# A change to a kernel

A Trainium2 kernel in raw Bass. Each change is traced through the code before it is run; then its result is given, and at the end why.

## The inputs

From the reference program:

~~~python
D_MODEL = 1024
BATCH = 1
SEQ = 256
DEPTH = 2
DEC_BATCH = 8
DEC_SEQ = 4
PAST_LEN = 1024
PAGE_SIZE = 128
N_EVEN = (DEPTH + 1) // 2
N_ODD = DEPTH // 2
HD_A = 64
D_A = D_MODEL // 2
H_A = D_A // HD_A
MOBA_BLOCK = 256
MOBA_TOPK = 3
Q_CHUNK = 16
N_BUCKETS = 32
MAX_DISTANCE = 128
C_CONV = D_MODEL // 2
CONV_W = 31
D_IN_EVEN = 3 * D_A + 2 * C_CONV
D_MIX_EVEN = D_A + C_CONV
D_GM = D_MODEL
GM_CHUNK = 128
G_C = 8
CG = D_GM // G_C
N_MEM = 256
H_X = 4
HD_X = D_MODEL // H_X
N_EXPERTS = 16
N_GROUPS = 4
EPG = N_EXPERTS // N_GROUPS
TOP_K = 2
D_FF = 512
ALPHA = (2 * DEPTH) ** 0.25
BETA = (8 * DEPTH) ** -0.25
LN_EPS = 1e-5
kernel_name = 'hybrid_moba_conv_gmlp_moe_decoder_step'
~~~

The reference program's inputs, by name, type and shape:

~~~text
x_prompt: float32 [1, 256, 1024]
x_sample: float32 [8, 4, 1024]
cache_k: float32 [1, 80, 128, 8, 64]
cache_v: float32 [1, 80, 128, 8, 64]
state_conv: float32 [1, 8, 30, 512]
cache_mem_k: float32 [2, 8, 256, 4, 256]
cache_mem_v: float32 [2, 8, 256, 4, 256]
page_table: int32 [8, 8]
mem_prompt: float32 [1, 256, 1024]
rel_bias: float32 [32, 8]
w_in_even: float32 [1, 1024, 2560]
conv_w: float32 [1, 31, 512]
conv_b: float32 [1, 512]
conv_ln_g: float32 [1, 512]
conv_ln_b: float32 [1, 512]
w_out_even: float32 [1, 1024, 1024]
w_in_odd: float32 [1, 1024, 2048]
sgu_ln_g: float32 [1, 1024]
sgu_ln_b: float32 [1, 1024]
sgu_w: float32 [1, 8, 128, 128]
sgu_b: float32 [1, 8, 128]
w_out_odd: float32 [1, 1024, 1024]
w_xq: float32 [2, 1024, 1024]
w_xkv: float32 [2, 1024, 2048]
w_xo: float32 [2, 1024, 1024]
w_router: float32 [1024, 16]
router_bias: float32 [16]
w_exp_gate: float32 [2, 16, 1024, 512]
w_exp_up: float32 [2, 16, 1024, 512]
w_exp_down: float32 [2, 16, 512, 1024]
ln_g: float32 [2, 3, 1024]
ln_b: float32 [2, 3, 1024]
~~~

## The kernel

This version passes the check below. Parts that the changes do not touch are left out, as marked.

~~~python
from contextlib import ExitStack
import numpy as np
import concourse.bass as bass
from concourse import mybir
ALU = mybir.AluOpType
ACT = mybir.ActivationFunctionType
X = mybir.AxisListType.X
F32 = mybir.dt.float32
I32 = mybir.dt.int32
BF16 = mybir.dt.bfloat16
P = 128
D = 1024
SEQ = 256
DB, DS = 8, 4
NTOK = SEQ + DB * DS
S0 = SEQ
DEPTH = 2
# ... lines 18 to 22 left out
NB_BUCKET, MAXDIST = 32, 128
NMEM, HX, HDX = 256, 4, 256
NE, NG, EPG, DFF = 16, 4, 4, 512
FT = D // P
ALPHA = (2 * DEPTH) ** 0.25
EPS = 1e-5
NEG = -1e30
MOBA = 256
SLOTS, EXTRA, CYCLE = 6, 5, 9
# ... lines 32 to 38 stand in the diff
NCONST = 536
CAP = 32
# ... lines 41 to 50 left out
def bucket(n):
    n = np.maximum(n, 0)
    half = NB_BUCKET // 2
# ... lines 54 to 111 left out
def tile_order():
    t = []
    def add(stage, n, owners):
        t.extend((stage, i, owners[i % len(owners)]) for i in range(n))
# ... lines 116 to 153 left out
    t.append(("mv0", 0, "s"))
    add("cvar", 1, "v")
    t.append(("mv0", 1, "s"))
# ... lines 157 to 168 stand in the diff
        t.append((f"mv{l}", 2, "s"))
        add(f"var{3 * l}", 1, "v")
        t.append((f"mv{l}", 3, "s"))
        add(f"xq{l}", 8, "vs")
# ... lines 173 to 195 left out
        if l + 1 < DEPTH:
            t += [(f"mk{l + 1}", 0, "s"), (f"mk{l + 1}", 1, "s")]
            t += [(f"mk{l + 1}", 2, "s"), (f"mk{l + 1}", 3, "s")]
# ... lines 199 to 204 stand in the diff
def build(nc, x_prompt, x_sample, cache_k, cache_v, state_conv, cache_mem_k, cache_mem_v, page_table,
          mem_prompt, rel_bias, w_in_even, conv_w, conv_b, conv_ln_g, conv_ln_b, w_out_even, w_in_odd,
          sgu_ln_g, sgu_ln_b, sgu_w, sgu_b, w_out_odd, w_xq, w_xkv, w_xo, w_router, router_bias,
# ... lines 208 to 211 left out
    UIDX = {u: i for i, u in enumerate(units)}
# ... lines 213 to 221 left out
    with ExitStack() as ctx:
        def sb(name, shape, dt=F32):
            return ctx.enter_context(nc.sbuf_tensor(name, shape, dt))
        def sem(name):
            return ctx.enter_context(nc.semaphore(name))
# ... lines 227 to 230 left out
        mixT, qT, xT = (tokens(n * FT * NTOK, FT) for n in range(3))
        rs, std = (acts[:, (3 * FT + n) * NTOK:(3 * FT + n + 1) * NTOK] for n in range(2))
# ... lines 233 to 235 left out
        ones_d = sb("ones_d", [P, P])
        parT = sb("parT", [P, FT, 14])
# ... lines 238 to 245 left out
        psS = ctx.enter_context(nc.psum_tensor("psS", [P, 2, 512], F32))
        psN = ctx.enter_context(nc.psum_tensor("psN", [P, 512], F32))
        psV = ctx.enter_context(nc.psum_tensor("psV", [P, 512], F32))
        def view(off, *shape):
            n = int(np.prod(shape))
            v = arena[:, off:off + n]
            if len(shape) == 2:
                return v.rearrange("p (a b) -> p a b", b=shape[1])
            if len(shape) == 3:
                return v.rearrange("p (a b c) -> p a b c", b=shape[1], c=shape[2])
            return v
        def flat(t, a, b):
            return t.rearrange("p f m -> p (f m)")[:, 0:a * b].rearrange("p (a b) -> p a b", b=b)
        ident = cst[:, C_ID:C_ID + P]
# ... lines 260 to 264 left out
        BIAS = view(4096, 8, 384)
# ... lines 266 to 275 left out
        vtok = view(13624, 3, 512)
        SBIAS = view(15160, 1024)
        OBIAS = view(16184, 2, 32)
        PTP = view(16248, 2, 384)
# ... lines 280 to 295 left out
        PX = view(8192, 8, 256)
        XPT = view(10240, 2, 512)
# ... lines 298 to 319 left out
        STATS = view(11848, 3, 2, 6)
        MV = view(11884, 3, 2)
        VE, SD, RS, NM = (view(11890 + 3 * i, 3) for i in range(4))
# ... lines 323 to 342 left out
        XR = work[:, 896:1152]
# ... lines 344 to 350 stand in the diff
        WBD = arena[0:32, 14848:15104].rearrange("p (g t) -> p g t", g=8)
        WMT = view(10784, 8, 128)
        rows_of = [P, P, DB * DS]
        def dram(name, *shape):
            return nc.dram_tensor(name, shape, F32, kind="Internal").ap()
        by_slot = dram("by_slot", NROW, D)
        unit_in = [sem(f"unit_in{i}") for i in range(SLOTS + EXTRA)]
        values_used = sem("values_used")
        acc_full = sem("acc_full")
        emptied = {"v": sem("emptied_by_dve"), "s": sem("emptied_by_act")}
# ... lines 361 to 371 left out
        dve_step = sem("dve_step")
# ... lines 373 to 384 left out
        squared = sem("squared")
# ... lines 386 to 389 left out
        squares_summed = sem("squares_summed")
        sq_c = sem("conv_squared")
# ... lines 392 to 402 stand in the diff
        ranks_ready = sem("ranks_ready")
# ... lines 404 to 423 left out
        sd_ready = sem("token_sd_ready")
        norm_ready = sem("token_norm_ready")
        normed = sem("token_normed")
        ln_rows = sem("final_gain_in")
# ... lines 428 to 434 left out
        act_step = sem("act_step")
# ... lines 436 to 460 left out
        mixed = sem("mixed")
# ... lines 462 to 472 left out
        def ACC(stage, i):
            return acc[:, TIDX[stage, i] % NACC, :]
        def full(eng, stage, i):
            eng.wait_ge(acc_full, FILLED[TIDX[stage, i] + 1])
# ... lines 477 to 479 left out
        def bank_free(pe, stage, i):
            n = TIDX[stage, i] - NACC
            while n >= 0 and OWNER[n] == "-":
                n -= NACC
            if n >= 0:
                pe.wait_ge(*emptied_by(n))
        def evacuated(eng, stage, i):
            eng.wait_ge(*emptied_by(TIDX[stage, i]))
# ... lines 488 to 514 left out
        def slot(u):
            return place(PLACE[u])
        GAMMA, BETA = (slot(UIDX["moe", DEPTH - 1, 3 * NE - 6])[:, 1024 * n:1024 * n + 1024] for n in range(2))
        free_a, free_b = slot(UIDX["moe", DEPTH - 1, 0]), slot(UIDX["moe", DEPTH - 1, 1])
        ROWS_A, ROWS_B = (s[:, 0:3072].rearrange("p (t d) -> p t d", t=3) for s in (free_a, free_b))
        KEPT = free_a[:, 3072:4096]
        LATE = free_b[:, 3648:3648 + 3 * HELD].rearrange("p (t m) -> p t m", t=3)
        LATE_T = free_b[0:HELD, 3072:3072 + NTOK]
        Z = [acc[:, 2:4, :], psS[:, :, :], acc[:, 0:2, :]]
        Z_ROWS = [z.rearrange("p h d -> p (h d)") for z in Z]
        LATE_PSUM = acc[0:HELD, 0, 0:NTOK]
        fill_w, fill_x = cst[0:CAP, 0:64].bitcast(BF16), cst[0:CAP, 0:256].bitcast(BF16)
        GONE, FLOOR, EPS_Z = PICK.rearrange("p t e -> p (t e)")[:, 0:6 * KEEP].rearrange("p (c a) -> p c a", a=6), KEY[:, 0:1], KEY[:, 1:2]
        LANDED = []
        total = [0] * (SLOTS + EXTRA)
        for n, k in enumerate(units):
            total[PLACE[n]] += 16 * (8 if k[0] in "KV" else 4 if k[0][:3] == "mem" else 1)
# ... lines 532 to 543 stand in the diff
            return 8 * turn_of(nth)
        READER = {("in_even", 0): ("q", 3), ("in_even", 1): ("k", 3), ("in_even", 2): ("v", 2),
                  ("in_even", 4): ("g", 3), ("in_even", 3): ("a", 3)}
        for g in range(2):
# ... lines 548 to 554 stand in the diff
                    READER["memK", l, g, h] = (f"xkt{l}", 16 * g + 8 * h + 7)
            for n in range(2):
                READER["out", l, n] = (f"o{l}", 4 * n + 3)
                READER["xq", l, n] = (f"xq{l}", 4 * n + 3)
                READER["xo", l, n] = (f"xo{l}", 4 * n + 3)
                READER["xkv", l, n] = (f"mk{l}", 2 * n + 1)
                READER["xkv", l, 2 + n] = (f"mv{l}", 2 * n + 1)
# ... lines 562 to 582 left out
        def _(sp):
# ... lines 584 to 588 left out
            def load(u, dst8):
                kind = units[u]
                s = unit_in[PLACE[u]]
                if kind[0] in "KV":
                    cache = cache_k if kind[0] == "K" else cache_v
                    _, g, c = kind
# ... lines 595 to 672 left out
        def _(pe):
            def mm(out, lhsT, rhs, first, last):
                return pe.matmul(out, lhsT, rhs, start=first, stop=last)
            def project(stage, u, rhs, j0, ready=None, cols=NTOK, order=tuple(range(8))):
                W = slot(u).rearrange("p (k n) -> p k n", k=8)
                arrived(pe, u)
                for j in range(4):
                    bank_free(pe, stage, j0 + j)
                    for k in order:
                        if ready and j == 0:
                            ready(k)
                        last = mm(ACC(stage, j0 + j)[:, 0:cols], W[:, k, P * j:P * j + P], rhs[:, k, :],
                                  k == order[0], k == order[-1])
                    last.then_inc(acc_full, 1)
            def mean_tile(stage, zz, w1, n, ready):
# ... lines 688 to 691 left out
                last.then_inc(acc_full, 1)
            def mean_of(stage, source, tiles):
                bank_free(pe, stage, 0)
                m = ACC(stage, 0)[:, 0:NTOK]
                pe.wait_ge(tiles_summed, sums_to(source) + 6)
# ... lines 697 to 715 stand in the diff
            pe.wait_ge(in_const, 16)
            pe.wait_ge(in_x, 32)
            for i in range(8):
                bank_free(pe, "x", i)
                for t in range(3):
                    n = P if t < 2 else 32
                    last = pe.transpose(ACC("x", i)[:, P * t:P * t + n], xtok[0:n, t, P * i:P * i + P], ident[0:n, 0:n])
                last.then_inc(acc_full, 1)
# ... lines 724 to 729 left out
            for t in range(2):
# ... lines 731 to 733 left out
                last.then_inc(acc_full, 1)
# ... lines 735 to 738 left out
            last.then_inc(acc_full, 1)
# ... lines 740 to 927 left out
            def memory_key_rows(l, i):
# ... lines 929 to 934 left out
                last.then_inc(acc_full, 1)
            def token_sums(l):
                nth = 3 * l + 1
                pe.wait_ge(router_weights, l + 1)
                mm(SHIFT, ones_d[:, :], wrt_b[:, :], True, True)
                for t, r in enumerate(rows_of):
                    for k in range(8):
                        if t == 0:
                            if k < 6:
                                pe.wait_ge(centered, 3 * turn_of(nth) + k // 2 + 1)
                            else:
                                evacuated(pe, f"mean{nth}", 0)
                        mm(LOGITS[0:r, NE * t:NE * t + NE], zT[:, k, P * t:P * t + r], wrt_g[:, k, :], k == 0, k == 7)
                pe.wait_ge(squares_summed, square_sums_to(f"xo{l}") + 4)
                for t, r in enumerate(rows_of):
                    last = mm(TOKEN_VAR[0:r, t:t + 1], mixT[:, 0, P * t:P * t + r], ones_d[:, 0:1], True, True)
                last.then_inc(router_full, 1)
            def cross(l):
# ... lines 953 to 959 stand in the diff
                            lambda k: pe.wait_ge(x_ready, xr(3 * l) + k + 1))
                for h in range(4):
                    evacuated(pe, f"xq{l}", 2 * h), evacuated(pe, f"xq{l}", 2 * h + 1)
                    bank_free(pe, f"xs{l}", h)
# ... lines 964 to 967 left out
                    last.then_inc(acc_full, 1)
                def turn_keys(i):
# ... lines 970 to 973 left out
                    for b4 in range(4):
# ... lines 975 to 980 left out
                        last.then_inc(acc_full, 1)
# ... lines 982 to 1104 left out
            def experts(l):
# ... lines 1106 to 1174 left out
                Wg, Wu, _ = matrices(0)
# ... lines 1176 to 1191 left out
                if l + 1 < DEPTH:
                    memory_keys(l + 1, (2, 3))
                    memory_values(l + 1, (0, 1))
                    for f in range(8):
# ... lines 1196 to 1200 left out
                        last.then_inc(acc_full, 1)
                else:
# ... lines 1203 to 1205 left out
                    for t, r in enumerate(rows_of):
# ... lines 1207 to 1209 left out
                        for half in range(2):
                            last = mm(Z[t][0:r, half, :], LATE_T[:, P * t:P * t + r], KEPT[0:HELD, 512 * half:512 * half + 512], False, True)
                        last.then_inc(z_ready, 1)
            for l in range(DEPTH):
# ... lines 1214 to 1264 stand in the diff
                                lambda k: pe.wait_ge(cv_ready, k - 3) if k >= 4 else evacuated(pe, "pvt1", 0),
                                order=(4, 5, 6, 7, 0, 1, 2, 3))
                cross(l)
                experts(l)
        def evac(eng, who, stage, n, body):
            for i in owned(who, stage, n):
                full(eng, stage, i)
                body(i, ACC(stage, i)).then_inc(emptied[who], 1)
# ... lines 1273 to 1280 left out
        def common(eng, who):
            copy, scale = copier(eng, who), scaler(eng, who)
            def rows(i):
                return P if i < 2 else 32
# ... lines 1285 to 1301 left out
            return dict(
# ... lines 1303 to 1318 left out
                mv=lambda l: evac(eng, who, f"mv{l}", 4, lambda i, a: copy(
                    mvtok[l][:, i % 2, 512 * (i // 2):512 * (i // 2) + 512], a)),
                memT=lambda l: evac(eng, who, f"memT{l}", 4, lambda i, a: copy(
                    memT[l][:, 2 * i:2 * i + 2, :], a.rearrange("p (f m) -> p f m", f=2))),
                xq=lambda l: evac(eng, who, f"xq{l}", 8, lambda i, a: scale(qT[:, i, :], a[:, 0:NTOK], HDX ** -0.5)),
                xkt=xkt,
# ... lines 1325 to 1332 stand in the diff
            full(eng, f"pvt{g}", 0)
            a = ACC(f"pvt{g}", 0).rearrange("p (f b c) -> p f b c", f=4, b=4)
            for f in range(4):
                for r in range(2):
                    rr = slice(64 * r, 64 * r + 64)
                    h = 2 * f + r
                    ins = copy(mixT[rr, f, S0 + 16 * g:S0 + 16 * g + 16].rearrange("p (b q) -> p b q", b=4),
                               a[rr, f, :, 4 * h:4 * h + 4])
            ins.then_inc(emptied[who], 1)
        def ptpo(eng, who, table, l=None):
            copy = copier(eng, who)
            for s, i in table:
# ... lines 1345 to 1349 left out
                if s == "pt":
                    if i >= 2:
                        full(eng, "po", i // 2 - 1)
                    ins = copy(PTP[:, i % 2, :], a[:, 0:384])
                elif s == "po":
                    ins = copy(mixT[:, i, 0:SEQ], a[:, 0:SEQ])
                elif s == "xpt":
                    if i >= 2:
                        full(eng, f"xpo{l}", i - 2)
                    ins = copy(XPT[:, i % 2, :], a)
                else:
                    ins = copy(mixT[:, 2 * i:2 * i + 2, 0:SEQ], a.rearrange("p (f q) -> p f q", f=2))
                ins.then_inc(emptied[who], 1)
        @block.vector
        def _(dve):
            steps = [0]
            def link(ins):
                steps[0] += 1
                ins.then_inc(dve_step, 1)
                dve.wait_ge(dve_step, steps[0])
            taps = [(w, f, part) for w in range(CW) for f in range(3) for part in range(2)]
            def conv_taps(n):
                for _ in range(min(n, len(taps) - done[0])):
# ... lines 1373 to 1376 left out
                    if w:
                        dve.wait_ge(conv_step, done[0] - 5)
                        ins = dve.scalar_tensor_tensor(out=y, in0=u, scalar=tap, in1=y, op0=ALU.mult, op1=ALU.add)
# ... lines 1380 to 1494 left out
            def center(stage, zz, n, done, step):
                full(dve, stage, 0)
                m = ACC(stage, 0)[:, 0:NTOK].unsqueeze(1).to_broadcast([P, step, NTOK])
                for c in range(0, n, step):
                    ins = dve.tensor_tensor(zz[:, c:c + step, :], zz[:, c:c + step, :], m, ALU.subtract)
                    ins.then_inc(done if c + step < n else emptied["v"], 1)
            def rstd(stage, signal_std, count):
                full(dve, stage, 0)
                dve.tensor_scalar(rs[:, :], ACC(stage, 0)[:, 0:NTOK], EPS, None, ALU.add)\
                    .then_inc(emptied["v"], 1)
                dve.wait_ge(signal_std, count)
                link(dve.reciprocal(rs[:, :], std[:, :]))
            dve.wait_ge(conv_pool, 2 * CW - 1)
            center("cmean", mixT[:, 4:8, :], 4, None, 4)
            rstd("cvar", std_c, 1)
            for f in range(4):
                dve.tensor_tensor(mixT[:, 4 + f, :], mixT[:, 4 + f, :], rs[:, :], ALU.mult).then_inc(scl_c, 1)
            def add_tile(source, tiles, i):
                evacuated(dve, source, i)
                if i > 1:
                    dve.wait_ge(tiles_summed, sums_to(source) + i - 1)
# ... lines 1516 to 1530 stand in the diff
                    dve.scalar_tensor_tensor(out=zT[:, i, :], in0=xT[:, i, :], scalar=ALPHA, in1=ACC(stage, i)[:, 0:NTOK],
                                             op0=ALU.mult, op1=ALU.add).then_inc(emptied["v"], 1)
                    if 1 <= i <= 6:
                        add_tile(stage, zT, i)
            def scale_tiles(nth, by):
                for f in range(8):
                    dve.scalar_tensor_tensor(out=zT[:, f, :], in0=zT[:, f, :], scalar=parT[:, f, nth:nth + 1],
                                             in1=by, op0=ALU.mult, op1=ALU.mult).then_inc(scaled, 1)
            def router_operands(l):
                nth = 3 * l + 1
# ... lines 1541 to 1545 left out
            def router_scores(l):
# ... lines 1547 to 1550 left out
                dve.tensor_scalar(VE[0:32, 2:3], TOKEN_VAR[0:32, 2:3], EPS, None, ALU.add).then_inc(router_var, 1)
# ... lines 1552 to 1557 left out
                dve.tensor_tensor(LG[:, 0:32].rearrange("p (t e) -> p t e", t=2), LOGITS[:, 0:32].rearrange("p (t e) -> p t e", t=2),
                                  RS[:, 0:2].unsqueeze(2).to_broadcast([P, 2, NE]), ALU.mult)
                link(dve.tensor_scalar(LG[0:32, 32:48], LOGITS[0:32, 32:48], RS[0:32, 2:3], None, ALU.mult))
                dve.scalar_tensor_tensor(out=LG.rearrange("p (t e) -> p t e", t=3),
                                         in0=SHIFT.unsqueeze(1).to_broadcast([P, 3, NE]), scalar=float(D),
# ... lines 1563 to 1584 stand in the diff
                        full(dve, "mix", g)
                        a = ACC("mix", g)
                        dve.tensor_tensor(mixT[:, g, 0:SEQ].rearrange("p (n t) -> p n t", n=2),
                                          a[:, 0:SEQ].rearrange("p (n t) -> p n t", n=2),
                                          BSG[:, g, :].unsqueeze(1).to_broadcast([P, 2, P]), ALU.add)
                        dve.tensor_tensor(mixT[:, g, S0:NTOK].rearrange("p (b s) -> p b s", b=8),
                                          a[:, S0:NTOK].rearrange("p (b s) -> p b s", b=8),
                                          BSG[:, g, 0:DS].unsqueeze(1).to_broadcast([P, DB, DS]), ALU.add)\
                            .then_inc(emptied["v"], 1)
                        evacuated(dve, "mix", g)
                        dve.tensor_tensor(mixT[:, g, :], mixT[:, g, :], qT[:, g, :], ALU.mult).then_inc(mixed, 1)
# ... lines 1596 to 1800 left out
                YA_L, YB = (YA, YB_OF[l]) if l + 1 < DEPTH else (ROWS_A, ROWS_B)
# ... lines 1802 to 1807 left out
                def x_and_both(t):
# ... lines 1809 to 1812 left out
                    ins = dve.scalar_tensor_tensor(out=YA_L[0:r, t, :] if l + 1 < DEPTH else Z_ROWS[t][0:r],
# ... lines 1814 to 1817 left out
                    else:
                        ins.then_inc(summed, 1)
                def z_stats(t, source):
                    r = rows_of[t]
                    for half in range(2):
                        ins = dve.bn_stats(STATS[0:r, t, half, :], source[half])
                    link(ins)
                    link(dve.bn_aggr(MV[0:r, t, :], STATS[0:r, t].rearrange("p a b -> p (a b)")))
                    dve.tensor_scalar(VE[0:r, t:t + 1], MV[0:r, t, 1:2], EPS / ALPHA ** 2, None, ALU.add).then_inc(var_ready, 1)
                def z_scale(t):
                    r = rows_of[t]
                    dve.wait_ge(sd_ready, 3 * l + t + 1)
                    link(dve.reciprocal(RS[0:r, t:t + 1], SD[0:r, t:t + 1]))
                    dve.scalar_tensor_tensor(out=NM[0:r, t:t + 1], in0=MV[0:r, t, 0:1], scalar=-1.0, in1=RS[0:r, t:t + 1],
# ... lines 1832 to 1842 stand in the diff
                    seq = cst[:, C_SEQ:C_SEQ + CAP].unsqueeze(1).to_broadcast([P, 6, CAP])
                    row6, wt6 = ROW.rearrange("p a t -> p (a t)"), WT.rearrange("p a t -> p (a t)")
                    if chunks_kept[0] == 0:
                        dve.memset(EPS_Z, EPS / ALPHA ** 2)
                        link(dve.tensor_scalar(FLOOR, LASTF, float(CAP), float(CAP - HELD), ALU.mult, ALU.add))
                        for c in range(KEEP):
                            ins = dve.tensor_scalar(GONE[:, c, :], row6, FLOOR, float(-CAP * c), ALU.subtract, ALU.add)
# ... lines 1850 to 1858 left out
                def rows_kept(c, n, signal):
                    dve.wait_ge(S.down, late + 2 + c)
                    for q in range(n):
                        ins = dve.tensor_copy(KEPT[CAP * c:CAP * c + CAP, 256 * q:256 * q + 256], psV[32 * q:32 * q + 32, 0:256])
                    ins.then_inc(signal, 1)
# ... lines 1864 to 1905 left out
        def _(act):
# ... lines 1907 to 1963 left out
            def root(signal, stage):
                evacuated(act, stage, 0)
                act.activation(std[:, :], rs[:, :], ACT.Sqrt).then_inc(signal, 1)
# ... lines 1967 to 1982 left out
            def memory_key_rows(l, i):
                full(act, f"mktok{l}", i)
                act.activation(mktok[l][:, i // 2, 512 * (i % 2):512 * (i % 2) + 512], ACC(f"mktok{l}", i), ACT.Copy)\
                    .then_inc(emptied["s"], 1)
            def memory_turned(l, i):
                full(act, f"memT{l}", i)
                act.activation(memT[l][:, 2 * i:2 * i + 2, :], ACC(f"memT{l}", i).rearrange("p (f m) -> p f m", f=2), ACT.Copy)\
                    .then_inc(emptied["s"], 1)
            def squares(nth):
                for c in range(4):
                    if c < 3:
                        act.wait_ge(centered, 3 * turn_of(nth) + c + 1)
                    else:
                        evacuated(act, f"mean{nth}", 0)
                    act.activation(mixT[:, 2 * c:2 * c + 2, :], zT[:, 2 * c:2 * c + 2, :], ACT.Square).then_inc(squared, 1)
            def finish(nth, tiles=range(8)):
                for f in tiles:
                    act.wait_ge(scaled, 8 * turn_of(nth) + f + 1)
                    act.activation(xT[:, f, :], zT[:, f, :], ACT.Identity, bias=parT[:, f, 6 + nth:7 + nth]).then_inc(x_ready, 1)
            def norm_rows(l, t):
                r = rows_of[t]
                act.wait_ge(norm_ready, 3 * l + t + 1)
                act.activation(YA[0:r, t, :], YA[0:r, t, :], ACT.Identity, bias=NM[0:r, t:t + 1],
                               scale=RS[0:r, t:t + 1]).then_inc(normed, 1)
            for l in range(DEPTH):
                if l:
# ... lines 2009 to 2028 stand in the diff
                finish(3 * l)
                memory_values(l, (3,))
                cm["xq"](l)
                nm = 3 + 6 * l
                for h in range(4):
                    act.wait_ge(negmax, nm + h + 1)
                    for t in range(2):
                        ins = act.activation(PX[:, 2 * h + t, :], ACC(f"xs{l}", h)[:, 256 * t:256 * t + 256], ACT.Exp,
                                             bias=st[:, 16 + 2 * h + t:17 + 2 * h + t],
                                             accum_out=st[:, 32 + 2 * h + t:33 + 2 * h + t])
                    ins.then_inc(emptied["s"], 1)
                for i in range(MEMORY_VALUES_AFTER + 2):
                    cm["xkt"](l, i)
                def mem_softmax(g):
                    act.wait_ge(negmax, nm + 4 + g + 1)
                    act.activation(XP[:, g, :], psS[:, g, 0:256], ACT.Exp, bias=st[:, 65 + g:66 + g],
                                   accum_out=st[:, 68 + g:69 + g]).then_inc(exp_done, 1)
# ... lines 2046 to 2111 left out
                else:
                    def rows_kept(c, quarters, signal):
                        act.wait_ge(S.down, last + 1 - (KEEP - 1 - c))
                        for q in quarters:
                            ins = act.activation(KEPT[CAP * c:CAP * c + CAP, 256 * q:256 * q + 256], psV[32 * q:32 * q + 32, 0:256],
                                                 ACT.Copy)
                        ins.then_inc(signal, 1)
# ... lines 2119 to 2123 left out
                    act.activation(SD[:, 0:1], VE[:, 0:1], ACT.Sqrt).then_inc(sd_ready, 1)
                    for t in (1, 2):
                        r = rows_of[t]
                        z, used = Z[t][0:r], ROWS_B[0:r, t, :].rearrange("p (h d) -> p h d", h=2)
                        total, middle, power = (STATS[0:r, t, 0, 0:1], MV[0:r, t, 0:1], STATS[0:r, t, 0, 1:2])
                        act.wait_ge(z_ready, t + 1)
                        act.activation(used, z, ACT.Identity, accum_out=total).then_inc(act_step, 1)
                        act.wait_ge(act_step, 3 * t - 2)
                        act.activation(middle, total, ACT.Copy, scale=-1.0 / D).then_inc(act_step, 1)
                        act.wait_ge(act_step, 3 * t - 1)
                        act.activation(used, z, ACT.Square, bias=middle, accum_out=power).then_inc(act_step, 1)
                        act.wait_ge(act_step, 3 * t)
                        act.activation(SD[0:r, t:t + 1], power, ACT.Sqrt, bias=EPS_Z[0:r], scale=1.0 / D).then_inc(sd_ready, 1)
        @block.gpsimd
        def _(pool):
            pool.dma_start(prow[0:6, :], ln_g.rearrange("l k d -> (l k) d")).then_inc(in_rows, 16)
            pool.dma_start(prow[6:12, :], ln_b.rearrange("l k d -> (l k) d")).then_inc(in_rows, 16)
            pool.dma_start(prow[12:13, :], sgu_ln_g).then_inc(in_rows, 16)
            pool.dma_start(prow[13:14, :], sgu_ln_b).then_inc(in_rows, 16)
# ... lines 2143 to 2160 left out
            pool.dma_start(new_v_prompt[0].rearrange(kv, p=P), vtok[:, 0:2, :]).then_inc(out_rest, 16)
# ... lines 2162 to 2170 left out
            def last_channels():
# ... lines 2172 to 2175 left out
                for w in range(CW):
# ... lines 2177 to 2184 left out
                    pool.wait_ge(conv_pool, 2 * w)
                    pool.tensor_tensor(y, y, t, ALU.add)
# ... lines 2187 to 2193 stand in the diff
                    pool.wait_ge(scores_read, 2)
                    pool.memset(NOUGHT, 0.0).then_inc(nought, 1)
# ... lines 2196 to 2226 left out
                YA_L, YB_L = (YA, YB_OF[l]) if l + 1 < DEPTH else (ROWS_A, ROWS_B)
                def gather(nth, t):
                    r = rows_of[t]
                    pool.indirect_dma_start((YA_L, YB_L)[nth][0:r, t, :], None, by_slot,
                                            bass.IndirectOffsetOnAxis(IDX[0:r, nth, t:t + 1], 0))\
                        .then_inc((gathered, gathered_first)[nth][t], 16)
# ... lines 2233 to 2236 left out
                if l + 1 < DEPTH:
                    pool.wait_ge(S.stored, 16 * last + 16)
                    pool.tensor_tensor(SPARE, LASTF[0:1], LASTF[0:1], ALU.add).then_inc(all_stored, 1)
                    pool.wait_ge(all_stored, 2 * l + 2)
# ... lines 2241 to 2246 stand in the diff
                    pool.dma_start(W4, sgu_w[0, :, 0:4, 0:4].rearrange("g t s -> t g s")).then_inc(g_in, 16)
                    pool.wait_ge(g_in, 48)
# ... lines 2249 to 2261 left out
def kernel(**inputs):
# ... lines 2263 to 2269 left out
    for name in _INS + list(consts):
        a = _np.ascontiguousarray(inputs[name] if name in inputs else consts[name])
        arrays[f"in_{name}"] = a
        args.append(nc.dram_tensor(f"in_{name}", a.shape, _mybir.dt.from_np(a.dtype), kind="ExternalInput").ap())
    for i, shape in enumerate(_OUTS):
        args.append(nc.dram_tensor(f"out_{i}", shape, _mybir.dt.float32, kind="ExternalOutput").ap())
# ... lines 2276 to 2278 left out
~~~

## The check

Each version is built for the chip and then run in the instruction-level simulator with its race detector on. The run must end, and the outputs must be finite and agree with the reference within bounds. A version can fail by a data race, a semaphore race, a deadlock, NaN or inf, wrong values, a read of memory that it has not written, or a refusal by the build. The simulator fills memory that was never written with NaN and refuses most reads of bytes that still belong to an earlier tile. The race detector takes semaphore waits and drains, with what follows from them, as order. Queue order serves between TensorE's matmuls and transposes, except in the row-tile case below; on another engine it does not order a compute instruction's write after an earlier compute instruction's read, whatever the distance. It also counts as data races, when nothing orders them, two engines on one PSUM bank and 32-partition quadrant, reads included; two matmuls from different row tiles of one tiling mode into one bank and quadrant; and two Pool instructions in which different Q7 cores both read or both write the same 16 partitions, the cores being counted from each operand's start partition. A wait on an engine's compute instruction covers its earlier compute instructions. Most reads of SBUF or PSUM bytes last written under another tensor's name are refused, padding included.

## Change 1, to the kernel above

~~~diff
--- before.py
+++ after.py
@@ -32,7 +32,7 @@
 KSTEPS, XSTEPS = 16, 8
 PROMPT_SCORES_AFTER, PROMPT_VALUES_AFTER, MEMORY_VALUES_AFTER = 1, 10, 5
 UNIT = 8 * 512
-WARM, WARM_V = 32, 22
+WARM, WARM_V = 32, 10
 NACC = 4
 C_ID, C_OWN, C_IDX, C_FIRST, C_TRI = 0, 128, 192, 196, 200
 C_BEFORE, C_ONCE, C_LIMIT, C_PLACE, C_BLOCK, C_REP, C_SEQ, C_DEAL = 216, 344, 392, 400, 416, 448, 480, 512
@@ -157,12 +157,10 @@
     for l in range(DEPTH):
         if l:
             add("u", 8, "s")
-            add("vv", 8, "s")
-            add("vmean", 1, "v")
-            add("vvar", 1, "v")
+            add("vt", 4, "s")
             add("wm", 2, "v")
+            t.append(("vt", 4, "s"))
             add("wbd", 1, "v")
-            add("vtok", 6, "vs")
             add("mix", 8, "v")
         add(f"o{l}", 8, "v")
         add(f"mean{3 * l}", 1, "v")
@@ -199,6 +197,7 @@
             t += [(f"mv{l + 1}", 0, "s"), (f"mv{l + 1}", 1, "s")]
             add(f"xf{l}", 8, "vs")
     return t
+VT = [(0, 0), (1, 0), (0, 1), (2, 0), (1, 1)]
 PTPO = [("pt", 0), ("pt", 1), ("pt", 2), ("pt", 3), ("po", 0), ("pt", 4), ("pt", 5), ("po", 1),
         ("pt", 6), ("pt", 7), ("po", 2), ("po", 3)]
 XPTPO = [("xpt", 0), ("xpt", 1), ("xpo", 0), ("xpt", 2), ("xpo", 1), ("xpt", 3), ("xpo", 2), ("xpo", 3)]
@@ -344,7 +343,7 @@
         G = work[:, 1152:1248].rearrange("p (t m) -> p t m", t=3)
         W4 = arena[0:DS, 10496:10528].rearrange("p (g t) -> p g t", g=8)
         W4R = arena[0:DS, 10528:10784].rearrange("p (g b t) -> p g b t", g=8, b=DB)
-        vT = view(0, 8, NTOK)
+        V_GAIN, V_SHIFT = view(0, 1024), view(1024, 1024)
         gvtok = view(2304, 3, 1024)
         WLD = view(8448, 8, 128)
         BSG = view(9472, 8, 128)
@@ -392,11 +391,10 @@
         std_c = sem("conv_std")
         scl_c = sem("conv_scaled")
         cv_ready = sem("conv_ready")
-        cen_v = sem("v_centered")
-        sq_v = sem("v_squared")
-        std_v = sem("v_std")
-        scl_v = sem("v_scaled")
-        vn_ready = sem("v_ready")
+        v_var = sem("v_token_var")
+        v_sd = sem("v_token_sd")
+        v_done = sem("v_normed")
+        v_rows = sem("v_gain_in")
         mem_in = [sem(f"mem_in{l}") for l in range(DEPTH)]
         qx_ready = sem("qx_ready")
         comb_ready = sem("comb_ready")
@@ -532,12 +530,11 @@
             LANDED.append(total[PLACE[n]])
         def arrived(eng, u, more=0):
             eng.wait_ge(unit_in[PLACE[u]], LANDED[u] + more)
-        NORMS = ["o0", "xo0", "vv", "o1", "xo1"]
-        DIRECT = ("vv",)
+        NORMS = ["o0", "xo0", "o1", "xo1"]
         def sums_to(source):
             return 6 * NORMS.index(source)
         def square_sums_to(source):
-            return sum(2 if n in DIRECT else 4 for n in NORMS[:NORMS.index(source)])
+            return 4 * NORMS.index(source)
         def turn_of(nth):
             return 2 * (nth // 3) + nth % 3
         def xr(nth):
@@ -548,7 +545,7 @@
             for c in range(4):
                 READER["K", g, c] = ("kt", 16 * g * 2 + 8 * c + 7)
         for n in range(4):
-            READER["in_odd", n] = (("u", "vv")[n // 2], 4 * (n % 2) + 3)
+            READER["in_odd", n] = ("u", 4 * n + 3) if n < 2 else ("vt", n + 1)
         for l in range(DEPTH):
             for g in range(2):
                 for h in range(2):
@@ -697,19 +694,11 @@
                 mm(m, ones_d[:, :], rs[:, :], True, False)
                 evacuated(pe, source, 7)
                 mm(m, ones_d[:, :], tiles[:, 7, :], False, True).then_inc(acc_full, 1)
-            def var_of(stage, source, squares, count):
+            def var_of(stage, source):
                 bank_free(pe, stage, 0)
                 m = ACC(stage, 0)[:, 0:NTOK]
-                if source in DIRECT:
-                    pe.wait_ge(squares_summed, square_sums_to(source) + 2)
-                    mm(m, ones_d[:, :], mixT[:, 0, :], True, False)
-                    mm(m, ones_d[:, :], mixT[:, 1, :], False, False)
-                    pe.wait_ge(squares, count)
-                    mm(m, ones_d[:, :], mixT[:, 6, :], False, False)
-                    mm(m, ones_d[:, :], mixT[:, 7, :], False, True).then_inc(acc_full, 1)
-                else:
-                    pe.wait_ge(squares_summed, square_sums_to(source) + 4)
-                    mm(m, ones_d[:, :], mixT[:, 0, :], True, True).then_inc(acc_full, 1)
+                pe.wait_ge(squares_summed, square_sums_to(source) + 4)
+                mm(m, ones_d[:, :], mixT[:, 0, :], True, True).then_inc(acc_full, 1)
             pe.wait_ge(ones_set, 1)
             for _ in range(WARM):
                 mm(psN[:, 0:64], ones_d[:, :], ones_d[:, 0:64], True, True)
@@ -953,7 +942,7 @@
                 nth = 3 * l + 1
                 mean_of(f"mean{3 * l}", f"o{l}", zT)
                 memory_values(l, (2,))
-                var_of(f"var{3 * l}", f"o{l}", squared, 4 * turn_of(3 * l) + 4)
+                var_of(f"var{3 * l}", f"o{l}")
                 memory_values(l, (3,))
                 for n in range(2):
                     project(f"xq{l}", UIDX["xq", l, n], xT, 4 * n,
@@ -1214,51 +1203,54 @@
                 if l:
                     for n in range(2):
                         project("u", UIDX["in_odd", n], xT, 4 * n, lambda k: evacuated(pe, f"xf{l - 1}", k))
-                    for n in range(2):
-                        project("vv", UIDX["in_odd", 2 + n], xT, 4 * n)
-                    mean_of("vmean", "vv", vT)
-                    for _ in range(WARM_V):
-                        mm(psN[:, 0:64], ones_d[:, :], ones_d[:, 0:64], True, True)
-                    var_of("vvar", "vv", sq_v, 4)
+                    Wv = [slot(UIDX["in_odd", 2 + n]).rearrange("p (k n) -> p k n", k=8) for n in range(2)]
+                    def token_tile(n):
+                        t, half = VT[n]
+                        bank_free(pe, "vt", n)
+                        for k in range(8):
+                            if t < 2:
+                                last = mm(ACC("vt", n), xT[:, k, P * t:P * t + P], Wv[half][:, k, :], k == 0, k == 7)
+                            else:
+                                for q in range(4):
+                                    last = mm(ACC("vt", n)[32 * q:32 * q + 32, 0:256], xT[:, k, S0:NTOK],
+                                              Wv[q // 2][:, k, 256 * (q % 2):256 * (q % 2) + 256], k == 0, k == 7)
+                        last.then_inc(acc_full, 1)
+                    arrived(pe, UIDX["in_odd", 2])
+                    token_tile(0)
+                    token_tile(1)
+                    arrived(pe, UIDX["in_odd", 3])
+                    token_tile(2)
+                    token_tile(3)
                     pe.wait_ge(w_masked, 1)
                     for i in range(2):
                         bank_free(pe, "wm", i)
                         for g in range(4):
                             last = pe.transpose(ACC("wm", i)[:, P * g:P * g + P], WLD[:, 4 * i + g, :], ident)
                         last.then_inc(acc_full, 1)
+                    token_tile(4)
                     pe.wait_ge(w_masked, 2)
                     bank_free(pe, "wbd", 0)
                     for g in range(8):
                         last = mm(ACC("wbd", 0)[0:32, 32 * g:32 * g + 32], W4R[:, g].rearrange("p b t -> p (b t)"),
                                   cst[0:DS, C_REP:C_REP + 32], True, True)
                     last.then_inc(acc_full, 1)
-                    for i in range(6):
-                        t, half = i // 2, i % 2
-                        n = P if t < 2 else 32
-                        bank_free(pe, "vtok", i)
-                        for f in range(4):
-                            if i < 2:
-                                pe.wait_ge(vn_ready, 4 * half + f + 1)
-                            last = pe.transpose(ACC("vtok", i)[0:n, P * f:P * f + P],
-                                                vT[:, 4 * half + f, P * t:P * t + n], ident)
-                        last.then_inc(acc_full, 1)
-                    for i in range(6):
-                        evacuated(pe, "vtok", i)
-                    evacuated(pe, "wm", 1), evacuated(pe, "wbd", 0)
+                    for _ in range(WARM_V):
+                        mm(psN[:, 0:64], ones_d[:, :], ones_d[:, 0:64], True, True)
+                    evacuated(pe, "wm", 1)
+                    pe.wait_ge(v_done, 3)
                     for g in range(8):
                         bank_free(pe, "mix", g)
                         for t in range(2):
                             mm(ACC("mix", g)[:, P * t:P * t + P], gvtok[:, t, P * g:P * g + P], WMT[:, g, :], True, True)
+                        evacuated(pe, "wbd", 0)
                         mm(ACC("mix", g)[:, S0:NTOK], gvtok[0:32, 2, P * g:P * g + P], WBD[:, g, :], True, True)\
                             .then_inc(acc_full, 1)
-                if l:
-                    pe.wait_ge(mixed, 8)
-                else:
+                if l == 0:
                     for i in range(4):
                         evacuated(pe, "po", i)
                 if l:
                     for n in range(2):
-                        project(f"o{l}", UIDX["out", l, n], mixT, 4 * n)
+                        project(f"o{l}", UIDX["out", l, n], mixT, 4 * n, lambda k: pe.wait_ge(mixed, k + 1))
                 else:
                     for n in range(2):
                         project(f"o{l}", UIDX["out", l, n], mixT, 4 * n,
@@ -1325,8 +1317,6 @@
                 xtok=lambda l: evac(eng, who, f"xtok{l}", 6, lambda i, a: copy(
                     XSPLIT[0:rows_of[i // 2], i // 2, :, 64 * (i % 2):64 * (i % 2) + 64],
                     a[0:rows_of[i // 2], :].rearrange("p (m k) -> p k m", k=8))),
-                vtok=lambda: evac(eng, who, "vtok", 6, lambda i, a: copy(
-                    gvtok[0:rows(i // 2), i // 2, 512 * (i % 2):512 * (i % 2) + 512], a[0:rows(i // 2), :])),
             )
         def sample_rows(eng, who, g):
             copy = copier(eng, who)
@@ -1516,15 +1506,14 @@
                 dve.tensor_tensor(rs[:, :], tiles[:, 0, :] if i == 1 else rs[:, :], tiles[:, i, :], ALU.add)\
                     .then_inc(tiles_summed, 1)
             def add_squares(source, squares, before):
-                for c in range(1, 3 if source in DIRECT else 4):
+                for c in range(1, 4):
                     dve.wait_ge(squares, before + c + 1)
                     if c > 1:
                         dve.wait_ge(squares_summed, square_sums_to(source) + c - 1)
                     dve.tensor_tensor(mixT[:, 0:2, :], mixT[:, 0:2, :], mixT[:, 2 * c:2 * c + 2, :], ALU.add)\
                         .then_inc(squares_summed, 1)
-                if source not in DIRECT:
-                    dve.wait_ge(squares_summed, square_sums_to(source) + 3)
-                    dve.tensor_tensor(mixT[:, 0, :], mixT[:, 0, :], mixT[:, 1, :], ALU.add).then_inc(squares_summed, 1)
+                dve.wait_ge(squares_summed, square_sums_to(source) + 3)
+                dve.tensor_tensor(mixT[:, 0, :], mixT[:, 0, :], mixT[:, 1, :], ALU.add).then_inc(squares_summed, 1)
             def residual(stage):
                 for i in range(8):
                     full(dve, stage, i)
@@ -1563,22 +1552,37 @@
                                          in1=LG.rearrange("p (t e) -> p t e", t=3), op0=ALU.mult, op1=ALU.add).then_inc(logits_ready, 1)
             for l in range(DEPTH):
                 if l:
-                    for i in range(1, 7):
-                        evacuated(dve, "vv", i - 1)
-                        add_tile("vv", vT, i)
-                    evacuated(dve, "vv", 7)
-                    center("vmean", vT, 8, cen_v, 2)
-                    add_squares("vv", sq_v, 0)
-                    rstd("vvar", std_v, 1)
-                    for f in range(8):
-                        dve.scalar_tensor_tensor(out=vT[:, f, :], in0=vT[:, f, :], scalar=parT[:, f, 12:13],
-                                                 in1=rs[:, :], op0=ALU.mult, op1=ALU.mult).then_inc(scl_v, 1)
+                    def v_stats(n):
+                        t, half = VT[n]
+                        r = rows_of[t]
+                        evacuated(dve, "vt", n)
+                        for h in ((half,) if t < 2 else (0, 1)):
+                            ins = dve.bn_stats(STATS[0:r, t, h, :], gvtok[0:r, t, 512 * h:512 * h + 512])
+                        link(ins)
+                    def v_norm(t, nth):
+                        r = rows_of[t]
+                        link(dve.bn_aggr(MV[0:r, t, :], STATS[0:r, t].rearrange("p a b -> p (a b)")))
+                        dve.tensor_scalar(VE[0:r, t:t + 1], MV[0:r, t, 1:2], EPS, None, ALU.add).then_inc(v_var, 1)
+                        dve.wait_ge(v_rows, 32)
+                        link(dve.scalar_tensor_tensor(out=gvtok[0:r, t, :], in0=gvtok[0:r, t, :], scalar=MV[0:r, t, 0:1],
+                                                      in1=V_GAIN[0:r, :], op0=ALU.subtract, op1=ALU.mult))
+                        dve.wait_ge(v_sd, nth)
+                        link(dve.reciprocal(RS[0:r, t:t + 1], SD[0:r, t:t + 1]))
+                        dve.scalar_tensor_tensor(out=gvtok[0:r, t, :], in0=gvtok[0:r, t, :], scalar=RS[0:r, t:t + 1],
+                                                 in1=V_SHIFT[0:r, :], op0=ALU.mult, op1=ALU.add).then_inc(v_done, 1)
+                    v_stats(0)
+                    v_stats(1)
+                    v_stats(2)
+                    v_norm(0, 1)
+                    v_stats(3)
+                    v_norm(2, 2)
                     evac(dve, "v", "wm", 2, lambda i, a: dve.tensor_copy(
                         WMT[:, 4 * i:4 * i + 4, :], a.rearrange("p (g t) -> p g t", g=4)))
+                    v_stats(4)
+                    v_norm(1, 3)
                     evac(dve, "v", "wbd", 1, lambda i, a: dve.tensor_tensor(
                         WBD, a[0:32, 0:256].rearrange("p (g t) -> p g t", g=8),
                         cst[0:32, C_BLOCK:C_BLOCK + 32].unsqueeze(1).to_broadcast([32, 8, 32]), ALU.mult))
-                    cm["vtok"]()
                     for i in range(8):
                         evacuated(dve, "u", i)
                     for g in range(8):
@@ -1832,11 +1836,13 @@
                                              op0=ALU.mult, op1=ALU.mult).then_inc(norm_ready, 1)
                 def y_rows(t, middle, away):
                     r = rows_of[t]
-                    dve.wait_ge(sd_ready, 3 * l + t + 1)
-                    link(dve.reciprocal(RS[0:r, t:t + 1], SD[0:r, t:t + 1]))
+                    if t:
+                        dve.wait_ge(act_step, 3 * t - 1)
                     dve.wait_ge(ln_rows, 32)
                     link(dve.scalar_tensor_tensor(out=ROWS_A[0:r, t, :], in0=Z_ROWS[t][0:r], scalar=middle,
                                                   in1=GAMMA[0:r, :], op0=away, op1=ALU.mult))
+                    dve.wait_ge(sd_ready, 3 * l + t + 1)
+                    link(dve.reciprocal(RS[0:r, t:t + 1], SD[0:r, t:t + 1]))
                     dve.scalar_tensor_tensor(out=ROWS_A[0:r, t, :], in0=ROWS_A[0:r, t, :], scalar=RS[0:r, t:t + 1],
                                              in1=BETA[0:r, :], op0=ALU.mult, op1=ALU.add).then_inc(y_done, 1)
                 def late_weights(chunks_kept):
@@ -2009,20 +2015,21 @@
                     for i in range(8):
                         full(act, "u", i)
                         act.activation(qT[:, i, :], ACC("u", i)[:, 0:NTOK], ACT.Gelu).then_inc(emptied["s"], 1)
-                    for i in range(8):
-                        full(act, "vv", i)
-                        act.activation(vT[:, i, :], ACC("vv", i)[:, 0:NTOK], ACT.Gelu).then_inc(emptied["s"], 1)
-                    for c in range(4):
-                        if c < 3:
-                            act.wait_ge(cen_v, c + 1)
+                    def v_root(t, nth):
+                        r = rows_of[t]
+                        act.wait_ge(v_var, nth)
+                        act.activation(SD[0:r, t:t + 1], VE[0:r, t:t + 1], ACT.Sqrt).then_inc(v_sd, 1)
+                    for n, (t, half) in enumerate(VT):
+                        full(act, "vt", n)
+                        if t < 2:
+                            act.activation(gvtok[:, t, 512 * half:512 * half + 512], ACC("vt", n), ACT.Gelu).then_inc(emptied["s"], 1)
                         else:
-                            evacuated(act, "vmean", 0)
-                        act.activation(mixT[:, 2 * c:2 * c + 2, :], vT[:, 2 * c:2 * c + 2, :], ACT.Square).then_inc(sq_v, 1)
-                    root(std_v, "vvar")
-                    for f in range(8):
-                        act.wait_ge(scl_v, f + 1)
-                        act.activation(vT[:, f, :], vT[:, f, :], ACT.Identity, bias=parT[:, f, 13:14]).then_inc(vn_ready, 1)
-                    cm["vtok"]()
+                            for q in range(4):
+                                ins = act.activation(gvtok[0:32, t, 256 * q:256 * q + 256], ACC("vt", n)[32 * q:32 * q + 32, 0:256],
+                                                     ACT.Gelu)
+                            ins.then_inc(emptied["s"], 1)
+                        if n >= 2:
+                            v_root(t, n - 1)
                 squares(3 * l)
                 memory_values(l, (2,))
                 root(std_ready, f"var{3 * l}")
@@ -2187,7 +2194,7 @@
                     pool.tensor_tensor(ys, ys, ts, ALU.add).then_inc(conv_pool, 1)
             for l in range(DEPTH):
                 if l:
-                    evacuated(pool, "vtok", 4), evacuated(pool, "vtok", 5)
+                    pool.wait_ge(v_done, 2)
                     pool.dma_start(new_gmlp_v[0].rearrange("b s d -> (b s) d"), gvtok[0:32, 2, :]).then_inc(out_rest, 16)
                 if l == 0:
                     last_channels()
@@ -2241,6 +2248,8 @@
                     gather(0, 0), gather(0, 1), gather(0, 2)
                 if l == 0:
                     pool.wait_ge(var_ready, 3)
+                    pool.dma_start(V_GAIN, sgu_ln_g.to_broadcast([P, D])).then_inc(v_rows, 16)
+                    pool.dma_start(V_SHIFT, sgu_ln_b.to_broadcast([P, D])).then_inc(v_rows, 16)
                     pool.dma_start(WLD, sgu_w[0].rearrange("g t s -> t g s")).then_inc(g_in, 16)
                     pool.dma_start(BSG, sgu_b.rearrange("a g t -> a (g t)").to_broadcast([P, D])
                                    .rearrange("p (g t) -> p g t", g=8)).then_inc(g_in, 16)
~~~

### Trace

1. Hunks in order.
- `WARM_V` 22 to 10.
- `tile_order`: `vv`, `vmean`, `vvar`, `vtok` go; layer 1 is u0-7, vt0-3, wm0-1, vt4, wbd, mix0-7.
- `VT` table of (t, half).
- `vT` replaced by `V_GAIN` (arena 0:1024) and `V_SHIFT` (1024:2048).
- Semaphores `v_var`, `v_sd`, `v_done`, `v_rows`.
- `NORMS` loses `vv`; square sums 4 each.
- `READER["in_odd", n]`.
- `var_of` simplified, caller too.
- PE layer 1: `token_tile`, waits `v_done`, per-k `mixed`.
- `cm["vtok"]` removed; `add_squares` simplified.
- DVE `v_stats`, `v_norm` on `gvtok`, `STATS`, `MV`, `VE`, `SD`, `RS`.
- `y_rows` reordered, new `act_step` wait.
- ACT Gelu into `gvtok`, `v_root`.
- Pool waits `v_done`; two broadcast DMAs.

2. Tile order against PE issue order. PE: u0-7, vt0-3, wm0-1, vt4, wbd, mix. Same as the list, one `acc_full` increment per tile. ACT owned order: u0-7, vt0-4; DVE: wm0, wm1, wbd, mix. `emptied` counts follow these orders.

3. Readers. in_odd 0, 1 give u3, u7. in_odd 2 (half 0) gives vt3: used by vt0, vt1, vt3 (q=0,1). in_odd 3 gives vt4: used by vt2, vt3, vt4. Both are the last users.

4. Deadlock? `bank_free` waits on the tile four back: vt0-3 wait u4-7; wm0 waits vt0, wm1 vt1, vt4 vt2, wbd vt3, mix0 wm0, mix1 wm1, mix2 vt4, mix3 wbd.
ACT: vt0, vt1, vt2, `v_root(0, 1)` needs v_var 1. DVE gives it after `v_stats(0..2)`, needing only vt0-2. ACT vt3, `v_root(2, 2)`; DVE `v_norm(2, 2)` after `v_stats(3)`. ACT vt4, `v_root(1, 3)`; DVE evacuates wm, `v_stats(4)`, `v_norm(1, 3)`. t sequence 0, 2, 1 on both engines. PE then waits v_done 3, which does not depend on wbd. DVE evacuates wbd afterwards; PE waits for it in mix0. Pool must issue the `v_rows` DMAs in layer 0, before its `v_done` wait. No cycle.

5. Sample tile vt3. Output `[32q:32q+32, 0:256]`, lhsT `xT[:, k, 256:288]` K=128, M=32, rhs 256 columns. Four groups in four quadrants of one bank, each started at k=0. The Trainium skill, "PSUM — Partial Sum Buffer", states that groups in different quadrants of a bank are independent and that column tiles may share a bank. Same row tile for all. q maps to `Wv[q // 2]` columns 256(q%2), feature 256q, matching `gvtok[0:32, 2, 256q:...]`. ACT reads partitions 32q and writes 0:32, the form of `rows_kept`; all starts are quadrant aligned. One `emptied` increment on the last of four covers the earlier ones.

6. New DVE operands. `bn_stats` over 512 columns into 6 values; `bn_aggr` over 12. `scalar_tensor_tensor` inputs and pointer scalar all start at partition 0. The formula is ((x − mean)·gain)·rstd + shift, correct. Each read-after-write is linked: `bn_stats` link, `bn_aggr` link, first stt link, reciprocal link. For t=0 both halves are written by n=0, 2; t=1 by n=1, 4; t=2 by n=3. `bn_stats` reads `gvtok` before the in-place write; the links order it.

7. Small buffers reused. `VE[:, t]` written by DVE, read by ACT after v_var; `SD` back after v_sd. Earlier users in layer 0: ACT Sqrt of `VE` precedes `sd_ready`, waited in `z_scale`. `RS` is read by ACT `norm_rows`; DVE has waited `evacuated(dve, "vt", n)`, a later ACT instruction, which covers it. ACT write of `SD` after the DVE read in `z_scale`: v_var comes from a later DVE instruction. Later router writes to `VE`/`RS` follow links and the v_sd 3 wait. `MV` read by the first stt is linked. No overlap of 11848:11899 with `WMT` (10784:11808).

8. `gvtok` (2304:5376) is now written earlier, at vt evacuation. Could layer-0 expert buffers still be live there? ACT's write follows `full(act, "vt", 0)`, after all u tiles, which waited `evacuated(pe, "xf0", k)` for all k. The xf transposes are the end of experts(0) on PE. The buffers' views are left out; the chain shown covers DVE and ACT work up to the xf evacuations.

9. `V_GAIN`/`V_SHIFT` DMA into arena 0:2048 in layer 0 after `var_ready >= 3`. Which views occupy 0:2048 then? `norm_rows` works in place on `YA` after `norm_ready`, which comes after `var_ready`, and the xf transposes read later. If `YA` began at offset 0 it would be overwritten. The neighbouring DMAs write 8448:10528 under the same wait. The `YA` and `YB_OF` definitions are left out, so this is undecided. Later overwrite of 0:2048 in layer 1 follows v_done-dependent work. Both DMAs add to `v_rows` and the only wait is for 32, the full total.

10. Removed waits. `pe.wait_ge(mixed, 8)` becomes `mixed >= k+1` at j==0; `mixed` counts g in order, one per `mixT[:, g]`. `evacuated(pe, "vtok")` is replaced by v_done 3, which covers all three tiles. Pool's v_done 2 is t=2, the second `v_norm`. Correct rows.
DVE writes `mixT[:, g]` in mix: earlier readers were previously covered through vvar. Now `full(dve, "mix", g)` covers PE's `token_sums(0)` read, and ACT by the vt waits. `WMT`: `evacuated(pe, "wm", 1)` covers wm0 too. Does o1 overlap mix on PSUM? o0 waits `bank_free` on mix4; DVE reads mix5-7 in other banks. `add_tile("o1", i=1)` writes `rs` with no wait; its earlier readers in layer 0 are covered by links and ACT waits since. The WARM_V matmuls into `psN` keep the old guard, PE position after u.

11. Counts. `sums_to`: o0 0, xo0 6, o1 12, xo1 18; six `add_tile` each with vv gone. `square_sums_to` 0, 4, 8, 12, four increments each. Consistent.

12. `y_rows`. For t=1, 2 the stt reads `Z_ROWS[t]` in PSUM after `act_step >= 3t-1`, that is 2 and 5: the Copy that writes `middle`. The next ACT instruction, `act.activation(used, z, ACT.Square, ...)`, waits on the same `act_step >= 3t-1` and reads `z = Z[t][0:r]`. Before, DVE first waited `sd_ready >= 3l+t+1`, incremented by the Sqrt after `act_step >= 3t`, which placed the DVE read after the Square. That wait now comes after the stt.

13. For t=1: Z[1] is `psS[:, 0:2, :]`, two banks, 128 partitions; `Z_ROWS[1]` is the same bytes. Does anything earlier on DVE cover act_step 3? `y_rows(0)` waits `sd_ready >= 4`, the first Sqrt, issued before the t loop on ACT. `ln_rows` is a DMA. Nothing printed orders the DVE read of `psS` against ACT's Square read. The call site is left out; the `if t` wait shows the path is taken for t=1, 2. For t=2 the same holds on `acc[:, 0:2]`, quadrant 0: count 5 against Square at 6. The PSUM page states that ScalarE-read with VectorE-read on one bank and quadrant collides, and the check counts it as a data race.

14. Weighing. Steps 2 to 11 close, apart from the unseen layout in step 9, which is possible only. Steps 12 and 13 give two unordered engines on one PSUM bank and quadrant in the final layer norm. Forecast: a data race between the DVE stt in `y_rows(1)` and the ACT Square on `psS`.

Verdict before the run: it fails with a data race (chance of passing: 7 in 100).

### Result

The version failed with a data race.

~~~text
PsumBankConflict: PSUM bank conflict (core 0): DVE READ(psS) and the earlier Activation READ(psS) both use PSUM bank 4, partitions 0-31, and nothing orders them: the earlier instruction is Activation instruction #468 and engine DVE is only synchronized with Activation instructions through #467.
Prior Instruction I-10132 : ACT Activation wait:S[act_step]>=2 out=[dt.float32@ring_set+21504:[[24576, 128], [1, 1024]], dt.float32@arena_set+11861:[[17408, 128], [1, 1]]] in=[dt.float32@psS_set:[[1024, 128], [1, 1024]], dt.float32@arena_set+11886:[[17408, 128], [1, 1]], 1, 0] func=ActivationFunctionType.Square  update:S[act_step]++1
Current Instruction I-9419 : DVE TensorScalarPtr wait:S[final_gain_in]>=32 out=[dt.float32@ring_set+17408:[[24576, 128], [1, 1024]]] in=[dt.float32@psS_set:[[1024, 128], [1, 1024]], dt.float32@arena_set+11886:[[17408, 128], [1, 1]], dt.float32@acts_set:[[9792, 128], [1, 1024]]] op0=AluOpType.add reverse0=False op1=AluOpType.mult reverse1=False apply_transpose=False is_tensor_scalar_addr=False is_scalar_tensor_tensor=True is_tensor_tensor_scan=False negate_second_output=False  update:S[dve_step]++1
~~~

## Trying a fix

Steps 12 and 13 found it: Activation #468 (I-10132) is the `ACT.Square` for t=1, #467 the Copy behind count 2, and DVE I-9419 the early multiply on `psS`. A repair can make DVE wait for the Square's own increment, count `3 * t`; t=2 shares the line.

~~~diff
--- before.py
+++ after.py
@@ -1838,5 +1838,5 @@
                     r = rows_of[t]
                     if t:
-                        dve.wait_ge(act_step, 3 * t - 1)
+                        dve.wait_ge(act_step, 3 * t)
                     dve.wait_ge(ln_rows, 32)
                     link(dve.scalar_tensor_tensor(out=ROWS_A[0:r, t, :], in0=Z_ROWS[t][0:r], scalar=middle,
~~~

Counts 3 and 6 come from the Square of t=1 and t=2, the last printed ACT read of each `Z[t]`, so both PSUM reads are ordered. ACT waits for count 3 before its fourth increment, so no semaphore race follows, and no ACT instruction shown waits on DVE here. The multiply still precedes the `sd_ready` wait. The remaining risk is a fault hidden behind this late one, or wrong values from left-out layouts; both look small. Chance of passing: 88 in 100.

The patched version passed the check.

The run confirms that waiting for count `3 * t` cures the fault; the patched version was not run on a chip. It gives up the overlap of DVE's multiply with ACT's Square, while the multiply stays ahead of the `sd_ready` wait. The same line also covers t=2, whose conflict was never reported, so that part is not proven alone. The left-out layouts named as a risk in the forecast raised no fault.

## Why change 1 failed

The deciding rule is in the Trainium skill, "PSUM — Partial Sum Buffer": two engines on one bank and quadrant collide, reads against reads included. The check applies the same rule. Before the change, the `sd_ready` wait stood first in `y_rows`, and the Sqrt behind it follows the Square's own increment. A chip would likely be harmed (not run): one count releases both reads, and the skill reports status 1004 and wrong read data when they overlap.

The trace in hindsight. The forecast was right. Steps 12 and 13 decided it and named the reported pair; the counts 2, 4, 5 and 6 recount correctly. A phrase of step 10 is false: it says that `add_tile` "writes `rs` with no wait", but `add_tile` opens with `evacuated(dve, source, i)`; only the `tiles_summed` wait is skipped at i=1. Steps 8, 9 and 13 rested partly on left-out lines, and step 10's `WARM_V` guard was a guess. The patched version keeps the `V_GAIN` and `V_SHIFT` DMAs and passes, which settles step 9's doubt in the simulator.

To carry over. When a wait is moved below a PSUM read or replaced by an earlier count, check that every access of another engine to that bank and quadrant, reads included, is still ordered before or after that read. A count that covers only the scalar the instruction needs is not enough.
